# A change to a kernel

A Trainium2 kernel in raw Bass. Each change is traced through the code before it is run; then its result is given, and at the end why.

## The inputs

From the reference program:

~~~python
D_MODEL = 1024
BATCH = 1
SEQ = 512
DEPTH = 2
DEC_BATCH = 8
DEC_SEQ = 8
PAST_LEN = 4096
PAGE_SIZE = 128
HEAD_DIM = 64
H_A = 8
H_B = 8
H_C = D_MODEL // HEAD_DIM
D_A = H_A * HEAD_DIM
D_B = H_B * HEAD_DIM
D_C = H_C * HEAD_DIM
LORA_W = 64
LORA_A = 64
LORA_G = 128
RW_SPLITS = (D_A, 2 * D_A, 3 * D_A, 3 * D_A + LORA_W, 3 * D_A + LORA_W + LORA_A)
RW_COLS = 3 * D_A + LORA_W + LORA_A + LORA_G
FOX_COLS = 3 * D_B + H_B
EVEN_COLS = RW_COLS + FOX_COLS
ODD_COLS = 3 * D_C
D_FF = 4 * D_MODEL
DIL_PAIRS = ((128, 1), (512, 4), (2048, 16))
MAX_WINDOW = max(w for w, _ in DIL_PAIRS)
Q_BLOCK = 128
ROPE_THETA = 10000.0
NORM_EPS = 1e-6
LNX_EPS = 64e-5
ATTN_SCALE = HEAD_DIM ** -0.5
N_EVEN = (DEPTH + 1) // 2
N_ODD = DEPTH // 2
f32 = jnp.float32
kernel_name = "rwkv7_fox_dilated_hybrid_step"
~~~

The reference program's inputs, by name, type and shape:

~~~text
x_prompt: float32 [1, 512, 1024]
x_sample: float32 [8, 8, 1024]
cache_fox_k: float32 [1, 320, 128, 8, 64]
cache_fox_v: float32 [1, 320, 128, 8, 64]
cache_fox_logf: float32 [1, 320, 128, 8]
state_rwkv_wkv: float32 [1, 8, 8, 64, 64]
state_rwkv_shift: float32 [1, 8, 1792]
state_dil_k: float32 [1, 8, 2048, 16, 64]
state_dil_v: float32 [1, 8, 2048, 16, 64]
page_table: int32 [8, 32]
c_prompt: float32 [1, 1024]
c_sample: float32 [8, 1024]
ada_w: float32 [2, 2, 1024, 3072]
ada_b: float32 [2, 2, 3072]
norm_pre: float32 [2, 2, 1024]
norm_post: float32 [2, 2, 1024]
mlp_up: float32 [2, 1024, 4096]
mlp_down: float32 [2, 4096, 1024]
ev_w_in: float32 [1, 1024, 3336]
ev_w_out: float32 [1, 1024, 1024]
rw_mu: float32 [1, 1792]
rw_w0: float32 [1, 512]
rw_w2: float32 [1, 64, 512]
rw_a0: float32 [1, 512]
rw_a2: float32 [1, 64, 512]
rw_g2: float32 [1, 128, 512]
rw_k_k: float32 [1, 512]
rw_k_a: float32 [1, 512]
rw_r_k: float32 [1, 8, 64]
rw_lnx_w: float32 [1, 512]
rw_lnx_b: float32 [1, 512]
fox_b_f: float32 [1, 8]
od_w_in: float32 [1, 1024, 3072]
od_w_out: float32 [1, 1024, 1024]
~~~

## The kernel

This version passes the check below. Parts that the changes do not touch are left out, as marked.

~~~python
from contextlib import ExitStack
import numpy as np
import concourse.bass as bass
from concourse import mybir
P = 128
D = 1024
KC = D // P
NPR = 512
NSEQ, NNEW = 8, 8
NDEC = NSEQ * NNEW
TOK = NPR + NDEC
HALF = TOK // 2
NTILE = NPR // P
HD = 64
DA = 512
RWC, FXC, ODC = 14, 12, 24
# ... lines 17 to 23 left out
NW = 4
BODY = 8
WSCALE = 64.0
# ... lines 27 to 36 left out
def shape_constants():
    i = np.arange(P)
    a, b = i[:, None], i[None, :]
    one = lambda m: m.astype(np.float32)
# ... lines 41 to 86 left out
    odd["cos"] = np.tile(np.cos(ang.astype(np.float64)), (4, 1))
    odd["sin"] = np.tile(np.sin(ang.astype(np.float64)), (4, 1))
# ... lines 89 to 120 left out
    def __init__(self, eng, sem, start=0):
        self.eng, self.sem, self.base, self.n = eng, sem, start, 0
# ... lines 123 to 130 left out
def build_trunk(nc, I, O):
# ... lines 132 to 134 left out
    def sem(name):
        count[0] += 1
        live.append(nc.alloc_semaphore(name=f"{name}_{count[0]}"))
        return live[-1]
    def recycle(mark):
        done = live[mark:]
# ... lines 141 to 143 left out
            def _(pool):
                nc.clear_and_free_semaphores(done)
# ... lines 146 to 151 left out
    def sb(scope, name, shape, dt=F32):
        count[0] += 1
        return scope.enter_context(nc.sbuf_tensor(f"{name}_{count[0]}", shape, dt))
    bank = [top.enter_context(nc.psum_tensor(f"bank{i}", [P, 512], F32)) for i in range(8)]
    flat = lambda t: t[:, :, :].rearrange("p a b -> p (a b)")
    (at_c, _), (at_rw, _), (at_od, _), _ = shape_constants()
    width = lambda at: sum(n for _, n in at.values())
    xT = sb(top, "xT", [P, KC, TOK])
    hT = sb(top, "hT", [P, KC, TOK])
    yT = sb(top, "yT", [P, KC, TOK])
    wring = [sb(top, f"wring{i}", [P, KC, P]) for i in range(NW)]
# ... lines 163 to 184 left out
    w_loaded = [sem(f"w_loaded{i}") for i in range(NW)]
    w_free = sem("w_free")
# ... lines 187 to 193 left out
    segs = [ada[0], (cols_of(I["ev_w_in"][0], RW_COLS), FXC, 1), (cols_of(I["ev_w_in"][0]), RWC, 1), *ada[1:3],
            (cols_of(I["ev_w_out"][0]), 8, 1), (cols_of(I["mlp_up"][0]), 32, 1), (cols_of(I["mlp_down"][0]), 32, 4),
            (cols_of(I["od_w_in"][0]), ODC, 1), ada[3], (cols_of(I["od_w_out"][0]), 8, 1),
            (cols_of(I["mlp_up"][1]), 32, 1), (cols_of(I["mlp_down"][1]), 32, 4)]
# ... lines 198 to 203 stand in the diff
            with eng.Fori(0, loops) as i:
                for s in range(BODY):
                    one(i, lo + s)
            lo += loops * BODY
        for s in range(lo, hi):
            one(0, s)
# ... lines 210 to 216 stand in the diff
                dst = dst.rearrange("p (a b) n -> p a (b n)", a=2)
            eng.dma_start(dst, view(s % parts, i * (BODY // parts) + s // parts)).then_inc(w_loaded[u % NW], 16)
        over_units(eng, lo, hi, one)
    def stream(eng, k):
        load_weights(eng, k, NW, segs[k][1])
# ... lines 222 to 228 stand in the diff
        rows_ok, rows_out, mod_mm, mod_ok = (sem(n) for n in ("rows_ok", "rows_out", "mod_mm", "mod_ok"))
        def group(pe, sub, c):
            g = 6 * subs.index(sub) + c
            pe.wait_ge(rows_out, g + 1)
            for s in range(4 * c, 4 * c + 4):
                unit(pe, sub, s, bank[4 + g % 2])
        def unit(pe, sub, s, out):
            w = wait_weights(pe, ADA[sub], 0, s).rearrange("p (a b) n -> p a (b n)", a=2)
            for g in range(4):
                a, half = g % 2, g // 2
                last = nc.tensor.matmul(out[32 * g:32 * g + 32, 0:256], scT[:, 2 * (s % 4) + a, :], w[:, a, 256 * half:256 * half + 256],
# ... lines 240 to 246 stand in the diff
            g = 6 * i + c
            eng.wait_ge(rows_ok, g + 1)
            if i >= len(modrow) and c == 0:
                eng.wait_ge(mod_mm, i - len(modrow) + 1)
            copy(modrow[i % len(modrow)][:, 2 * P * c:2 * P * c + 2 * P], bank[4 + g % 2][:, 0:2 * P]).then_inc(rows_out, 1)
        def turn_mod(pe, sub):
            i = subs.index(sub)
            pe.wait_ge(rows_out, 6 * i + 6 + 2)
# ... lines 255 to 260 left out
        def finish_mod(dve, sub):
            o, i = 24 * sub, subs.index(sub)
            dve.wait_ge(mod_mm, i + 1)
            for half in range(2):
                for b in range(2):
                    a = o + 2 * half + b
                    nc.vector.tensor_tensor(mod[:, a:o + 24:4, :], bank[6 + i % 2][:, 0:216].rearrange(
                        "p (j b h c) -> p b h j c", b=2, h=2, c=9)[:, b, half],
                        abT[:, a:o + 24:4].unsqueeze(2).to_broadcast([P, 6, 9]), ALU.add).then_inc(mod_ok, 1)
            dve.wait_ge(mod_ok, 6 * i + 4)
            nc.vector.scalar_tensor_tensor(mod[:, o + 8:o + 16, :], mod[:, o + 8:o + 16, :], 1.0,
                                           vec[:, V_PRE + 8 * sub:V_PRE + 8 * sub + 8].unsqueeze(2).to_broadcast([P, 8, 9]),
                                           ALU.add, ALU.mult).then_inc(mod_ok, 1)
# ... lines 274 to 279 left out
    def load_and_turn(decay):
        with ExitStack() as sc:
# ... lines 282 to 287 left out
            cond = conditioning([0], modrow)
# ... lines 289 to 297 left out
            rows = [("rw_mu", V_MU, 14), ("rw_w0", V_W0, 4), ("rw_a0", V_A0, 4), ("rw_k_k", V_KK, 4), ("rw_k_a", V_KA, 4),
# ... lines 299 to 310 left out
            with nc.Block() as block:
                @block.sync
                def _(sp):
                    sp.dma_start(crow[0:1, :], I["c_prompt"]).then_inc(c_in, 16)
                    sp.dma_start(crow[1:9, :], I["c_sample"]).then_inc(c_in, 16)
                    sp.dma_start(cst[:, :], I["cst_common"]).then_inc(cst_in, 16)
                    sp.dma_start(xrow[:, 0:4, :], I["x_prompt"][0].rearrange("(t p) n -> p t n", p=P)).then_inc(x_in, 16)
                    sp.dma_start(xrow[0:NDEC, 4, :], I["x_sample"].rearrange("b t n -> (b t) n")).then_inc(x_in, 16)
                    load_weights(sp, ADA[0], 0, NW)
                    sp.dma_start(pgc[:, :], I["cst_pages"]).then_inc(pg_in, 16)
                    stream(sp, ADA[0])
                @block.tensor
                def _(pe):
# ... lines 324 to 351 left out
                    def turn_pages(g, heads):
# ... lines 353 to 360 left out
                        for h in heads:
                            for b in range(4):
                                rows = slice(32 * b, 32 * b + 32)
# ... lines 364 to 448 left out
                        cond["copy"](dve, nc.vector.tensor_copy, 0, c)
# ... lines 450 to 478 left out
    def split_views(t):
        v = flat(t).bitcast(F16).rearrange("p (m k t) -> p m k t", m=2, t=TOK)
        return v[:, 0], v[:, 1]
# ... lines 482 to 501 left out
    def renorm(sub, add, whole=False, root_known=False):
        high, rest = split_views(yT)
# ... lines 504 to 510 left out
        def on_pe(pe):
            if root_known:
                return
            for k in range(KC):
                pe.wait_ge(squared, k + 1)
                last = ones_sums(pe, bank[6:8], hT[:, k, :], k == 0, k == KC - 1)
            last.then_inc(sum2, 1)
# ... lines 518 to 541 left out
        def on_dve(dve, splits):
# ... lines 543 to 552 left out
            def unit(k):
# ... lines 554 to 575 left out
    def mixed_split():
        high, rest = split_views(hT)
# ... lines 578 to 582 left out
        def on_dve(dve, splits):
            splits()
            for k in range(KC):
                dve.wait_ge(high_ok, k + 1)
                nc.vector.tensor_tensor(rest[:, k, :], yT[:, k, :], high[:, k, :], ALU.subtract).then_inc(rest_ok, 1)
# ... lines 588 to 590 left out
    def project_gated(k, rhs, sub, before=None, sp_last=None):
# ... lines 592 to 594 left out
        def copy_act(act, oc, ps):
            act.wait_ge(acc_ok, oc + 1)
            nc.scalar.activation(sq[:, 0:HALF], ps[:, 0:HALF], ACT.Square, scale=scale).then_inc(sq_a, 1)
            return nc.scalar.mul(yT[:, oc, 0:HALF], ps[:, 0:HALF], mod[:, G + oc, 0:1])
        def copy_dve(dve, oc, ps):
            n = NPR - HALF
            dve.wait_ge(acc_ok, oc + 1)
            nc.vector.tensor_copy(sq[:, HALF:TOK], ps[:, 0:HALF]).then_inc(sq_d, 1)
            dve.wait_ge(sq_d, 2 * oc + 1)
            nc.vector.scalar_tensor_tensor(sq[:, HALF:TOK], sq[:, HALF:TOK], scale * scale, sq[:, HALF:TOK], ALU.mult, ALU.mult).then_inc(sq_d, 1)
            nc.vector.tensor_tensor(dec(yT[:, oc, NPR:TOK]), dec(ps[:, n:HALF]), per_seq(G + oc), ALU.mult).then_inc(smp_d, 1)
            return nc.vector.tensor_scalar(yT[:, oc, HALF:NPR], ps[:, 0:n], mod[:, G + oc, 0:1], None, ALU.mult)
        smp_d = sem("smp_d")
        def on_pool(pool):
            nc.gpsimd.memset(acc[:, :], 0.0).then_inc(acc_ok, 1)
            for oc in range(KC - 1):
# ... lines 611 to 613 left out
                nc.gpsimd.tensor_tensor(acc[:, :], acc[:, :], sq[:, :], ALU.add).then_inc(acc_ok, 1)
# ... lines 615 to 619 left out
            ones_sums(pe, bank[4:6], sq, False, True)
        def after_dve(dve):
            dve.wait_ge(smp_d, KC)
# ... lines 623 to 629 stand in the diff
        between = between or {}
        unit_ok, high_ok, dve_out = sem("unit_ok"), sem("high_ok"), sem("dve_out")
        act_out = act_done or sem("act_out")
        with ExitStack() as sc:
            WH = [sb(sc, f"WH{i}", [P, KC, P], F16) for i in range(2)]
            WL = [sb(sc, f"WL{i}", [P, KC, P], F16) for i in range(2)]
            def with_next(eng, split, evacuate, first, extra, done):
                def one(i, s):
                    split(i, s + 1)
                    evacuate(i, s)
                    if s in extra:
                        extra[s](eng, done)
# ... lines 642 to 650 left out
                if unrolled:
                    for s in range(lo, n - 1):
                        one(0, s)
                else:
                    over_units(eng, lo, n - 1, one)
                evacuate(0, n - 1)
            with nc.Block() as block:
                @block.sync
# ... lines 659 to 671 stand in the diff
                    def chunk(s, c):
                        b = 2 * (s // parts % 2)
                        for m, (w, x) in enumerate(((WH, high), (WH, rest), (WL, high))):
                            for h in range(2):
                                last = nc.tensor.matmul(bank[b + h][:, 0:HALF], w[s % 2][:, c, :],
                                                        x[:, s % parts * KC + c, h * HALF:(h + 1) * HALF],
                                                        start=(s % parts == 0 and c == 0 and m == 0),
                                                        stop=(s % parts == parts - 1 and c == KC - 1 and m == 2))
                        return last
# ... lines 681 to 691 stand in the diff
                        room(0, 1)
                        for c in range(KC):
                            before["ready"](pe, c)
                            for s in range(2):
# ... lines 696 to 702 stand in the diff
                def _(act):
                    act.sem_inc(unit_ok, 2)
                    act.sem_inc(act_out, 2)
                    def split(i, s):
                        w = wait_weights(act, k, i, s)
                        act.wait_ge(unit_ok, i * BODY + (s + 1))
                        nc.scalar.mul(WH[s % 2][:, :, :], w[:, :, :], WSCALE).then_inc(high_ok, 1)
                    def evacuate(i, s):
                        if s % parts < parts - 1:
                            return
                        act.wait_ge(unit_ok, i * BODY + (s + 3))
                        if single:
                            act.wait_ge(act_out, out(i, s) + 2)
                        copy_act(act, out(i, s), bank[2 * (s // parts % 2)]).then_inc(act_out, 1)
                    with_next(act, split, evacuate, before and before["act"], between.get("act", {}), act_out)
                    if after_act:
                        after_act(act)
                @block.vector
# ... lines 721 to 727 stand in the diff
                        if s % parts < parts - 1:
                            return
                        dve.wait_ge(unit_ok, i * BODY + (s + 3))
                        if single:
                            dve.wait_ge(dve_out, out(i, s) + 2)
                        copy_dve(dve, out(i, s), bank[2 * (s // parts % 2) + 1]).then_inc(dve_out, 1)
                    with_next(dve, split, evacuate, before and before["dve"], between.get("dve", {}), dve_out)
# ... lines 735 to 737 left out
                def _(pool):
                    if on_pool:
                        on_pool(pool)
    def project_mixed(k, sub, sp_last=None):
        project_gated(k, split_views(hT), sub, before=mixed_split(), sp_last=sp_last)
    def scaled_copies(dst, scale=1 / WSCALE):
        return (lambda e, oc, ps: nc.scalar.mul(chunk_at(dst, oc, 0, HALF), ps[:, 0:HALF], scale),
                lambda e, oc, ps: nc.vector.tensor_scalar(chunk_at(dst, oc, HALF, TOK), ps[:, 0:HALF], scale, None, ALU.mult))
    def chunk_at(dst, oc, lo, hi):
        return dst[:, ds(oc, 1), lo:hi].rearrange("p a n -> p (a n)")
    def mlp(up, down, sub):
        with ExitStack() as sc:
            uT = sb(sc, "uT", [P, FF // P, TOK])
            high, rest = split_views(uT)
# ... lines 752 to 774 left out
            project_split(up, split_views(yT), act_copy, dve_copy, on_pool=on_pool, act_done=high_a, single=True,
                          before=renorm(sub, True))
            project_gated(down, (high, rest), sub)
    def turn_rows(jobs, extra=None):
        turned, a_out, d_out = sem("row_turned"), sem("row_a"), sem("row_d")
        groups = []
        for src, c0, n, rows in jobs:
# ... lines 782 to 784 left out
        with nc.Block() as block:
            @block.tensor
            def _(pe):
                for g, (src, c0, q, t, rows) in enumerate(groups):
                    if g >= 4:
                        pe.wait_ge(d_out if g % 2 else a_out, (g - 4) // 2 + 1)
                    m = P if t < NTILE else NDEC
                    for j in range(4):
                        last = nc.tensor.transpose(bank[g % 4][0:m, j * P:(j + 1) * P], src[:, c0 + q + j, t * P:t * P + m], ident)
# ... lines 794 to 796 left out
            @block.scalar
            def _(act):
                for g, (src, c0, q, t, rows) in enumerate(groups):
# ... lines 800 to 806 stand in the diff
            def _(dve):
                for g, (src, c0, q, t, rows) in enumerate(groups):
# ... lines 809 to 815 stand in the diff
            def _(sp):
                if extra:
                    extra["sp"](sp, a_out, d_out)
    stored = sem("stored")
    n_stored = [0]
    def store(eng, dst, src):
        n_stored[0] += 1
        eng.dma_start(dst, src).then_inc(stored, 16)
    def all_stored(eng):
        eng.wait_ge(stored, 16 * n_stored[0])
# ... lines 826 to 837 stand in the diff
        rsum, rinv = (sb(scope, n, [P, SR, 2]) for n in ("rsum", "rinv"))
        DG = [t[:, 0:NPR].rearrange("p (t q) -> p t q", q=P) for t in (std, rstd)]
# ... lines 840 to 845 left out
        with nc.Block() as block:
            @block.tensor
            def _(pe):
                def scores(U):
# ... lines 850 to 859 left out
                    for h in range(2 if late_mask is not None else 0):
                        nc.tensor.matmul(scored(U, h)[:, n - P:n], ident, late_mask, start=False, stop=True).then_inc(score_ok, 1)
                def turn(U):
# ... lines 863 to 897 left out
            def _(dve):
                def add_max(U):
# ... lines 900 to 903 left out
                    for h in range(2):
                        dve.wait_ge(score_ok, 2 * U + h + 1)
                        nc.vector.scalar_tensor_tensor(S[U % SR][:, h, 0:n], scored(U, h)[:, 0:n], SCALE, bias_of(2 * pr + h, n),
                                                       ALU.mult, ALU.add).then_inc(add_ok, 1)
# ... lines 908 to 910 left out
                    nc.vector.tensor_reduce(nmx[:, U % SR, :], S[U % SR][:, :, 0:n], AX.X, ALU.max, negate=True).then_inc(max_ok, 1)
                def invert(U):
                    dve.wait_ge(exp_ok, 2 * U + 2)
                    if U >= SR:
# ... lines 915 to 920 stand in the diff
                    nc.vector.tensor_tensor(yT[:, chunk0 + pr, 0:NPR], yT[:, chunk0 + pr, 0:NPR], total[:, :], ALU.mult).then_inc(oc_ok, 1)
                for U in range(NU):
# ... lines 923 to 929 left out
                dve.wait_ge(oc_ok, npairs)
# ... lines 931 to 956 left out
            def _(pool):
                for U in range(NU):
                    pr, qt = divmod(U, 4)
                    pool.wait_ge(inv_ok, U + 1)
                    if qt == 0 and pr:
                        pool.wait_ge(sum_ok, pr)
                    for h in range(2):
                        nc.gpsimd.tensor_scalar(DG[h][:, qt, :], ident, rinv[:, U % SR, h:h + 1], None, ALU.mult).then_inc(dg_ok, 1)
    def attend_past(nt, E, TU, KR, VR, LEAD, chunk0, Q, KNEW, VNEW, load_k, load_v, bias_of, new_bias_of, LANDED=16):
        QB, QH, QL = Q
# ... lines 967 to 983 left out
        with ExitStack() as sc:
# ... lines 985 to 1027 left out
            with nc.Block() as block:
                @block.sync
                def _(sp):
                    for t in range(NT_):
                        if t >= KR:
                            sp.wait_ge(kt_ok, (t - KR + 1) * TU)
                        load_k(sp, t, K[t % KR], k_in[t % KR])
                    for x in range(VR, nt):
                        if x < VR + KR or x in late:
                            take_v(sp, LAST + x)
                @block.gpsimd
                def _(pool):
                    for t in range(NT_):
                        if t % nt == VR - 1:
                            s = t // nt
                            pool.wait_ge(cmx_ok, 2 * s + 2)
                            nc.gpsimd.partition_all_reduce(amx[:, s % 2, :], cmx[:, s % 2, :], P, RMAX).then_inc(amx_ok, 1)
                        x = t - LAST
                        if x < VR or (x >= VR + KR and x not in late):
                            take_v(pool, t)
                @block.tensor
                def _(pe):
                    def turn(n):
# ... lines 1051 to 1150 left out
                def _(dve):
# ... lines 1152 to 1229 left out
                    for vb in range(2 * E):
                        nb = 4 // E
                        for half_ in range(E):
                            for hp in range(2):
                                c, col = chunk0 + 4 * half_, NPR + vb * nb * 8
                                src = bank[vb][64 * hp:64 * hp + 64, :].rearrange("d (b e j r) -> d e j b r", b=nb, e=E, j=4)[:, half_, :, :, 8 * hp:8 * hp + 8]
                                dst = yT[64 * hp:64 * hp + 64, c:c + 4, col:col + nb * 8].rearrange("d j (b q) -> d j b q", b=nb)
                                nc.vector.tensor_copy(dst, src).then_inc(back_out, 1)
                    dve.wait_ge(back_out, 4 * E * E)
    def query_steps(Q, src, halves):
        dst, high, rest = Q
        zero, qb_ok = sem("zero"), sem("qb_ok")
        def on_dve(dve):
# ... lines 1243 to 1245 left out
            for half in range(halves):
                for j in range(4):
                    for hp in range(2):
                        r = slice(64 * hp, 64 * hp + 64)
                        n += 1
                        nc.vector.tensor_scalar(dst[r, half::halves, j, 8 * hp:8 * hp + 8], dec(src[r, 4 * half + j, NPR:TOK]), SCALE, None,
                                                ALU.mult).then_inc(qb_ok, 1)
            dve.wait_ge(qb_ok, n)
            nc.vector.tensor_copy(high[:, :, :, :], dst[:, :, :, :]).then_inc(qb_ok, 1)
            dve.wait_ge(qb_ok, n + 1)
# ... lines 1256 to 1267 stand in the diff
            KNEW = sb(outer, "KNEW", [P, 4, NDEC])
            VNEW = sb(outer, "VNEW", [P, 512])
            nbias = sb(outer, "nbias", [NDEC, NSEQ, 8, 8])
            lfrows = sb(outer, "lfrows", [P, 5, 8])
            with ExitStack() as sc:
                qkvT = sb(sc, "qkvT", [P, FXC, TOK])
                krows = sb(sc, "krows", [P, 5, 512])
                vrows = sb(sc, "vrows", [P, 5, 512])
                lf = std[0:8, :]
                t1, t2 = hT[0:8, 0, :], hT[0:8, 1, :]
                ncum = rstd[0:8, 0:NPR]
                minus = flat(hT)[0:8, 2 * TOK:2 * TOK + 8 * P].rearrange("p (h n) -> p h n", h=8)
                NB = sb(sc, "NB", [P, 8, NPR])
# ... lines 1281 to 1287 stand in the diff
                            last = nc.tensor.matmul(bank[4 + h][0:8, 0:HALF], wf[:, k, :], hT[:, k, h * HALF:(h + 1) * HALF],
                                                    start=(k == 0), stop=(k == KC - 1))
                    last.then_inc(f_mm, 1)
                def f_sum(dve, done):
                    dve.wait_ge(f_mm, 1)
                    for h in range(2):
                        nc.vector.tensor_scalar(lf[:, h * HALF:(h + 1) * HALF], bank[4 + h][0:8, 0:HALF], bf_sb[:, 0:1], None, ALU.add).then_inc(z_ok, 1)
# ... lines 1295 to 1305 left out
                def f_scan(dve, done):
# ... lines 1307 to 1310 left out
                    nc.vector.tensor_tensor_scan(ncum[:, :], C["ones"][0:8, 0:1].to_broadcast([8, NPR]), lf[:, 0:NPR], 0.0, ALU.mult, ALU.add).then_inc(f_d, 1)
                    nc.vector.tensor_scalar(minus[:, :, :], C["sel8"][0:8, :].unsqueeze(2).to_broadcast([8, 8, P]), -1.0, None, ALU.mult).then_inc(f_d, 1)
                def bias_rows(pe, first_head):
                    pe.wait_ge(f_d, 3)
                    if first_head:
                        pe.wait_ge(nb_out, first_head)
                    for h in range(first_head, first_head + 4):
                        nc.tensor.matmul(bank[4 + h % 4][:, :], minus[:, h, :], ncum[:, :], start=True, stop=True).then_inc(nb_mm, 1)
                def bias_out(eng, copy, heads):
                    for h in heads:
                        eng.wait_ge(nb_mm, h + 1)
                        copy(NB[:, h, :], bank[4 + h % 4][:, :]).then_inc(nb_out, 1)
                def take_queries(dve, done):
                    dve.wait_ge(done, 2 + 4)
                    steps(dve)
                def take_keys(dve, done):
                    bias_out(dve, nc.vector.tensor_copy, (1, 3))
# ... lines 1328 to 1334 stand in the diff
                project_split(FOXIN, split_views(yT), *scaled_copies(qkvT), before=first, between=between)
                lt_ok, lt_out, nb_ok, new_c = sem("lt_ok"), sem("lt_out"), sem("nb_ok"), sem("new_c")
                def pe_extra(pe):
                    for t in range(NTILE + 1):
                        m = P if t < NTILE else NDEC
# ... lines 1340 to 1344 left out
                def act_extra(act):
                    nc.scalar.copy(split_views(hT)[0], split_views(yT)[0]).then_inc(moved, 1)
                def dve_extra(dve, a_out):
                    nc.vector.tensor_copy(split_views(hT)[1], split_views(yT)[1]).then_inc(moved, 1)
                    dve.wait_ge(a_out, 3)
                    nc.vector.tensor_copy(VNEW[0:NDEC, :], vrows[0:NDEC, 4, :]).then_inc(new_c, 1)
# ... lines 1351 to 1354 left out
                    nc.vector.tensor_tensor(nbias[:, :, :, :].rearrange("p b h q -> p b h q"),
                                            bank[5][0:NDEC, 0:8].unsqueeze(1).unsqueeze(3).to_broadcast([NDEC, NSEQ, 8, 8]),
                                            C["mask_new"][0:NDEC, :].rearrange("p (b q) -> p b q", b=NSEQ).unsqueeze(2).to_broadcast([NDEC, NSEQ, 8, 8]),
                                            ALU.add).then_inc(new_c, 1)
                def stores(sp, a_out, d_out):
                    sp.wait_ge(a_out, 3)
                    sp.wait_ge(d_out, 2)
                    store_tiles(sp, vrows, O["fox_v_p"], O["fox_v_s"])
                    sp.wait_ge(a_out, 5)
                    sp.wait_ge(d_out, 5)
# ... lines 1365 to 1371 stand in the diff
                    @block.sync
                    def _(sp):
                        all_stored(sp)
            def load_page(cache):
                src = I[cache][0].rearrange("n p h d -> n p (h d)")
                def load(eng, n, dst, done):
                    for a in range(2):
                        page = eng.value_load(pt_sb[0:1, 2 * n + a:2 * n + a + 1], min_val=0, max_val=319)
                        eng.dma_start(dst[a:P:2, :], src[ds(page, 1), :, :].rearrange("a (p e) n -> (a p) (e n)", e=2)).then_inc(done, 16)
                return load
            def bias_of(vs, t0, n):
# ... lines 1383 to 1386 left out
    def rwkv():
        with ExitStack() as sc:
# ... lines 1389 to 1393 left out
            R = {k: rc[:, o:o + n] for k, (o, n) in at_rw.items()}
            S = [sb(sc, f"S{i}", [P, 4, 64]) for i in range(2)]
# ... lines 1396 to 1403 left out
            cond = conditioning([1, 2], [modrow0, later[:, 0:12 * P]])
# ... lines 1405 to 1415 left out
                def _(sp):
                    sp.dma_start(shrow, I["state_rwkv_shift"][0]).then_inc(sh_in, 16)
                    sp.dma_start(rc[:, :], I["cst_rwkv"]).then_inc(rc_in, 16)
                    load_weights(sp, ADA[1], NW, 24)
                    sp.wait_ge(rc_in, 16)
                    sp.wait_ge(l_o, 4)
                    store(sp, O["shift_p"], lst[0:1, :])
                    store(sp, O["shift_s"], lst[1:9, :])
# ... lines 1424 to 1436 left out
                def _(act):
                    act.wait_ge(l_t, 1)
                    for g in range(4):
                        n = 512 if g < 3 else 256
                        nc.scalar.copy(lst[:, g * 512:g * 512 + n], bank[1 + g][0:9, 0:n]).then_inc(l_o, 1)
                    cond["room"](act)
                    for c in range(6):
                        cond["copy"](act, nc.scalar.copy, 1, c)
# ... lines 1445 to 1464 left out
            with nc.Block() as block:
                @block.sync
                def _(sp):
                    load_weights(sp, ADA[2], 0, 8)
                    all_stored(sp)
# ... lines 1470 to 1488 left out
                def _(pe):
                    pe.wait_ge(th, 2)
                    for j, (kind, c) in enumerate(jobs):
# ... lines 1492 to 1494 left out
                        src = (tw, p[64:128, 12, :], tg)[kind]
# ... lines 1496 to 1502 left out
                def _(dve):
                    for c in range(4):
                        nc.vector.tensor_scalar(d[:, 4 + c, :], p[:, 4 + c, :], vec[:, V_KK + c:V_KK + c + 1], None, ALU.mult).then_inc(kk1, 1)
                    dve.wait_ge(kk1, 4)
                    nc.vector.tensor_tensor(e[:, :, 0, :], d[:, 4:8, :], d[:, 4:8, :], ALU.mult).then_inc(kk2, 1)
# ... lines 1508 to 1513 left out
            halves = [(c, h, slice(h * HALF, (h + 1) * HALF)) for c in range(4) for h in range(2)]
# ... lines 1515 to 1517 left out
                def _(sp):
                    load_weights(sp, ADA[2], 8, 24)
                    load_weights(sp, EVOUT, 0, NW)
# ... lines 1521 to 1611 left out
                def _(sp):
                    sp.dma_start(s0v[:, :, :, :], I["state_rwkv_wkv"][0].rearrange("b h v k -> v b h k")).then_inc(s0_in, 16)
# ... lines 1614 to 1917 left out
            with nc.Block() as block:
                @block.sync
                def _(sp):
                    sp.wait_ge(f_d, 4)
                    sp.wait_ge(f_a, 5)
                    store(sp, O["wkv_s"].rearrange("b h v k -> v b h k"), sout.rearrange("p b (h k) -> p b h k", h=8))
                    store(sp, O["wkv_p"].rearrange("h v k -> v h k"), pout.rearrange("p (h k) -> p h k", h=8))
# ... lines 1925 to 2047 left out
                def _(dve):
# ... lines 2049 to 2052 left out
                    def spread(pr, m):
                        src = row[0:NDEC, 0, :] if m == 0 else nU
# ... lines 2055 to 2125 left out
                    for c in range(4):
                        nc.vector.tensor_scalar(y[:, c, new], y[:, c, new], vec[:, V_LW + c:V_LW + c + 1], vec[:, V_LB + c:V_LB + c + 1],
                                                ALU.mult, ALU.add).then_inc(scaled, 1)
                    dve.wait_ge(scaled, 9)
                    nc.vector.tensor_tensor(y[:, :, new], y[:, :, new], bonus[:, :, new], ALU.add).then_inc(plus, 1)
                    dve.wait_ge(plus, 5)
                    nc.vector.tensor_tensor(yT[:, 0:4, new], yT[:, 0:4, new], y[:, :, new], ALU.mult).then_inc(fin, 1)
# ... lines 2133 to 2135 left out
    def dilated():
        with ExitStack() as outer:
            odd_consts = sb(outer, "odd_consts", [P, width(at_od)])
            R = {k: odd_consts[:, o:o + n] for k, (o, n) in at_od.items()}
            QB, QH, QL = [sb(outer, n, [P, 2 * NSEQ, 4, 16], dt) for n, dt in (("QBd", F32), ("QHd", F16), ("QLd", F16))]
            KNEW = sb(outer, "KNEWd", [P, 8, NDEC])
            VNEW = sb(outer, "VNEWd", [P, D])
            oc_in = sem("oc_in")
            def load_consts(sp):
# ... lines 2145 to 2220 stand in the diff
                        all_stored(sp)
            def load_tile(name):
                src = I[name][0].rearrange("b w h d -> b w (h d)")
                early = src.rearrange("b (g r) n -> b g r n", r=16)
                def load(eng, n, dst, done):
                    seq, tile = divmod(n, DILT)
                    if tile < 6:
                        a = early[seq:seq + 1, tile * 16:(tile + 1) * 16, 0:8, :].rearrange("a g r n -> (a g) r n")
                    else:
                        a = src[seq:seq + 1, 1536 + (tile - 6) * P:1536 + (tile - 5) * P, :].rearrange("a w n -> (a w) n")
                    eng.dma_start(dst[:, :], a).then_inc(done, 16)
# ... lines 2232 to 2235 left out
    def add_and_store():
        std1, inv1, scaled, added, turned, row_a, smp_a = (sem(n) for n in ("std1", "inv1", "scaled", "added", "turned", "row_a", "smp_a"))
        with ExitStack() as sc:
            rows = sb(sc, "orows", [P, 5, D])
# ... lines 2240 to 2242 left out
                def _(act):
                    roots(act, bank[4:6], std1)
                    for c in range(KC):
                        act.wait_ge(turned, c + 1)
                        nc.scalar.copy(rows[:, 0:NTILE, c * P:(c + 1) * P], bank[c % 2][:, :].rearrange("p (t n) -> p t n", t=NTILE)).then_inc(row_a, 1)
                        nc.scalar.copy(rows[0:NDEC, NTILE, c * P:(c + 1) * P], bank[2 + c % 2][0:NDEC, 0:P]).then_inc(smp_a, 1)
                @block.vector
                def _(dve):
                    inverse(dve, std1, inv1)
                    add_chunks(dve, scaled, added)
                    dve.wait_ge(added, KC)
# ... lines 2254 to 2264 left out
                def _(sp):
                    for c in range(2, KC + 1, 2):
                        cols = slice((c - 2) * P, c * P)
                        sp.wait_ge(row_a, c)
                        store(sp, out[:, :, cols], rows[:, 0:NTILE, cols])
                        sp.wait_ge(smp_a, c)
                        store(sp, O["y_sample"][:, cols], rows[0:NDEC, NTILE, cols])
                    all_stored(sp)
# ... lines 2273 to 2303 left out
    for name, (_, a) in zip(("cst_common", "cst_rwkv", "cst_odd", "cst_pages"), shape_constants()):
        arrays[f"in_{name}"] = a
        ins[name] = nc.dram_tensor(f"in_{name}", a.shape, F32, kind="ExternalInput").ap()
    for name, shape, _ in _OUTS:
# ... lines 2308 to 2311 left out
~~~

## The check

Each version is built for the chip and then run in the instruction-level simulator with its race detector on. The run must end, and the outputs must be finite and agree with the reference within bounds. A version can fail by a data race, a semaphore race, a deadlock, NaN or inf, wrong values, a read of memory that it has not written, or a refusal by the build. The simulator fills memory that was never written with NaN and refuses most reads of bytes that still belong to an earlier tile.

## Change 1, to the kernel above

~~~diff
--- before.py
+++ after.py
@@ -198,6 +198,12 @@
     ADA, FOXIN, RWIN = (0, 3, 4, 9), 1, 2
     EVOUT, UP0, DOWN0, ODIN, ODOUT, UP1, DOWN1 = 5, 6, 7, 8, 10, 11, 12
     seg_base = [sum(n for _, n, _ in segs[:i]) for i in range(len(segs))]
+    def place(k, s):
+        if k == ODIN and s > 3:
+            return seg_base[ODIN] + 2 * s - 3
+        if k == ADA[3]:
+            return seg_base[ODIN] + min(2 * s + 4, s + 24)
+        return seg_base[k] + s
     def over_units(eng, lo, hi, one):
         loops = (hi - lo) // BODY
         if loops >= 2:
@@ -210,7 +216,7 @@
     def load_weights(eng, k, lo, hi):
         view, _, parts = segs[k]
         def one(i, s):
-            u = seg_base[k] + s
+            u = place(k, s)
             wait_apart(eng, w_free, i * BODY + (u + 1))
             dst = wring[u % NW][:, :, :]
             if k in ADA:
@@ -222,7 +228,7 @@
         if k + 1 < len(segs):
             load_weights(eng, k + 1, 0, NW)
     def wait_weights(pe, k, i, s):
-        u = seg_base[k] + s
+        u = place(k, s)
         pe.wait_ge(w_loaded[u % NW], i * (16 * BODY // NW) + 16 * (u // NW + 1))
         return wring[u % NW]
     def conditioning(subs, modrow):
@@ -240,7 +246,7 @@
                                         start=(s % 4 == 0), stop=(s % 4 == 3), tile_position=(0, 32 * g))
             last.then_inc(w_free, 1)
             if s % 4 == 3:
-                pe.wait_ge(w_free, NW + seg_base[ADA[sub]] + s + 1)
+                pe.wait_ge(w_free, NW + place(ADA[sub], s) + 1)
                 pe.sem_inc(rows_ok, 1)
         def copy_rows(eng, copy, sub, c):
             i = subs.index(sub)
@@ -623,7 +629,7 @@
         project_split(k, rhs, copy_act, copy_dve, after_pe=after_pe, after_dve=after_dve, on_pool=on_pool, before=before, unrolled=True,
                       sp_last=sp_last)
     def project_split(k, rhs, copy_act, copy_dve, after_pe=None, after_act=None, after_dve=None, on_pool=None, on_sp=None, act_done=None, single=False, before=None,
-                      unrolled=False, sp_last=None, between=None):
+                      unrolled=False, sp_last=None, between=None, load=None):
         high, rest = rhs
         _, n, parts = segs[k]
         out = lambda i, s: i * (BODY // parts) + s // parts
@@ -659,13 +665,16 @@
                 def _(sp):
                     if on_sp:
                         on_sp(sp)
-                    stream(sp, k)
+                    if load:
+                        load(sp)
+                    else:
+                        stream(sp, k)
                     if sp_last:
                         sp_last(sp)
                 @block.tensor
                 def _(pe):
                     def room(i, s):
-                        pe.wait_ge(w_free, i * BODY + (NW + seg_base[k] + s + 1))
+                        pe.wait_ge(w_free, i * BODY + (NW + place(k, s) + 1))
                         if s % parts == 0:
                             pe.wait_ge(act_out, out(i, s) + 1)
                             pe.wait_ge(dve_out, out(i, s) + 1)
@@ -681,11 +690,15 @@
                     def one(i, s):
                         room(i, s)
                         for c in range(KC):
+                            if c == KC - 1 and s in pe_within:
+                                if s + 1 < n:
+                                    pe.wait_ge(w_free, NW + place(k, s + 1) + 1)
+                                pe_within[s](pe)
                             last = chunk(s, c)
                         last.then_inc(unit_ok, 1)
                         if s in pe_extra:
-                            pe_extra[s](pe)
-                    pe_extra = between.get("pe", {})
+                            pe_extra[s](pe, act_out, dve_out)
+                    pe_extra, pe_within = between.get("pe", {}), between.get("within", {})
                     if before:
                         before["pe"](pe)
                         room(0, 0)
@@ -696,7 +709,11 @@
                                 last = chunk(s, c)
                                 if c == KC - 1:
                                     last.then_inc(unit_ok, 1)
-                    over_units(pe, 2 if before else 0, n, one)
+                    if unrolled:
+                        for s in range(2 if before else 0, n):
+                            one(0, s)
+                    else:
+                        over_units(pe, 2 if before else 0, n, one)
                     if after_pe:
                         after_pe(pe)
                 @block.scalar
@@ -721,7 +738,7 @@
                 def _(dve):
                     dve.sem_inc(dve_out, 2)
                     def split(i, s):
-                        w = wring[(seg_base[k] + s) % NW]
+                        w = wring[place(k, s) % NW]
                         dve.wait_ge(high_ok, i * BODY + (s + 1))
                         nc.vector.scalar_tensor_tensor(WL[s % 2][:, :, :], w[:, :, :], WSCALE, WH[s % 2][:, :, :], ALU.mult, ALU.subtract).then_inc(w_free, 1)
                     def evacuate(i, s):
@@ -800,7 +817,7 @@
                     if g % 2 == 0:
                         m = P if t < NTILE else NDEC
                         act.wait_ge(turned, g + 1)
-                        nc.scalar.copy(rows[0:m, t, q * P:(q + 4) * P], bank[g % 4][0:m, :]).then_inc(a_out, 1)
+                        nc.scalar.copy(rows(t)[0:m, q * P:(q + 4) * P], bank[g % 4][0:m, :]).then_inc(a_out, 1)
                 if extra:
                     extra["act"](act)
             @block.vector
@@ -809,7 +826,7 @@
                     if g % 2 == 1:
                         m = P if t < NTILE else NDEC
                         dve.wait_ge(turned, g + 1)
-                        nc.vector.tensor_copy(rows[0:m, t, q * P:(q + 4) * P], bank[g % 4][0:m, :]).then_inc(d_out, 1)
+                        nc.vector.tensor_copy(rows(t)[0:m, q * P:(q + 4) * P], bank[g % 4][0:m, :]).then_inc(d_out, 1)
                 if extra:
                     extra["dve"](dve, a_out)
             @block.sync
@@ -826,12 +843,7 @@
     def store_tiles(sp, rows, prompt_out, sample_out):
         store(sp, prompt_out.rearrange("(t p) n -> p t n", p=P), rows[:, 0:NTILE, :])
         store(sp, sample_out, rows[0:NDEC, NTILE, :])
-    def store_rows(rows, prompt_out, sample_out, wait=True):
-        with nc.Block() as block:
-            @block.sync
-            def _(sp):
-                store_tiles(sp, rows, prompt_out, sample_out)
-    def attend_prompt(npairs, qT, kT, vrows, chunk0, bias_of, scope, S, PT, late_mask=None):
+    def attend_prompt(npairs, qT, kT, vrows, chunk0, bias_of, scope, S, PT, late_mask=None, out_room=None):
         NU = 4 * npairs
         SR = len(S)
         nmx = sb(scope, "nmx", [P, SR, 2])
@@ -915,6 +927,8 @@
                         dve.wait_ge(dg_ok, 2 * (U - SR) + 2)
                     nc.vector.reciprocal(rinv[:, U % SR, :], rsum[:, U % SR, :]).then_inc(inv_ok, 1)
                 def out(pr):
+                    if out_room and pr == 0:
+                        out_room(dve)
                     dve.wait_ge(o_ok, pr + 1)
                     nc.vector.tensor_copy(yT[:, chunk0 + pr, 0:NPR], mixed[:, :]).then_inc(scale_ok, 1)
                     dve.wait_ge(scale_ok, pr + 1)
@@ -1256,12 +1270,6 @@
             nc.vector.tensor_tensor(rest[:, :, :, :], dst[:, :, :, :], high[:, :, :, :], ALU.subtract).then_inc(qb_ok, 1)
             dve.wait_ge(qb_ok, n + 2)
         return on_dve
-    def build_queries(Q, src, halves):
-        steps = query_steps(Q, src, halves)
-        with nc.Block() as block:
-            @block.vector
-            def _(dve):
-                steps(dve)
     def fox(decay):
         with ExitStack() as outer:
             QB, QH, QL = [sb(outer, n, [P, NSEQ, 4, 16], dt) for n, dt in (("QB", F32), ("QH", F16), ("QL", F16))]
@@ -1281,7 +1289,7 @@
                 f_mm, z_ok, e_ok, f_d, nb_mm, nb_out, knew = (sem(n) for n in ("f_mm", "z_ok", "e_ok", "f_d", "nb_mm", "nb_out", "knew"))
                 first = renorm(0, False, whole=True, root_known=True)
                 steps = query_steps((QB, QH, QL), qkvT, 1)
-                def f_pe(pe):
+                def f_pe(pe, act_out, dve_out):
                     first["whole"](pe)
                     for k in range(KC):
                         for h in range(2):
@@ -1328,7 +1336,7 @@
                     dve.wait_ge(done, 2 + 8)
                     nc.vector.tensor_copy(KNEW[:, :, :], qkvT[:, 4:8, NPR:TOK]).then_inc(knew, 1)
                     nc.vector.memset(VNEW[NDEC:P, :], 0.0).then_inc(knew, 1)
-                between = {"pe": {4: f_pe, 8: lambda pe: bias_rows(pe, 0), 10: lambda pe: bias_rows(pe, 4)},
+                between = {"pe": {4: f_pe, 8: lambda pe, a, d: bias_rows(pe, 0), 10: lambda pe, a, d: bias_rows(pe, 4)},
                            "act": {5: f_abs, 6: f_exp, 7: f_log, 9: lambda act, done: bias_out(act, nc.scalar.copy, (0, 2)),
                                    10: lambda act, done: bias_out(act, nc.scalar.copy, (4, 6))},
                            "dve": {5: f_sum, 6: take_queries, 7: f_scan, 9: take_keys, 10: lambda dve, done: bias_out(dve, nc.vector.tensor_copy, (5, 7))}}
@@ -1365,7 +1373,7 @@
                     store_tiles(sp, krows, O["fox_k_p"], O["fox_k_s"])
                     sp.wait_ge(lt_out, 2)
                     store_tiles(sp, lfrows, O["fox_logf_p"], O["fox_logf_s"])
-                turn_rows([(qkvT, 8, 4, vrows), (qkvT, 4, 4, krows)], {"pe": pe_extra, "dve": dve_extra, "act": act_extra, "sp": stores})
+                turn_rows([(qkvT, 8, 4, lambda t: vrows[:, t, :]), (qkvT, 4, 4, lambda t: krows[:, t, :])], {"pe": pe_extra, "dve": dve_extra, "act": act_extra, "sp": stores})
                 attend_prompt(4, qkvT[:, 0:4, :], qkvT[:, 4:8, :], vrows, 4, lambda h, n: NB[:, h, 0:n], sc,
                               [sb(sc, f"S{i}", [P, 2, NPR]) for i in range(3)], [sb(sc, f"PT{i}", [P, 2, 13, P]) for i in range(2)], C["causal"])
                 with nc.Block() as block:
@@ -2145,76 +2153,80 @@
                 sp.dma_start(odd_consts[:, :], I["cst_odd"]).then_inc(oc_in, 16)
             with ExitStack() as sc:
                 qkvT = sb(sc, "qkvTd", [P, ODC, TOK])
-                project_split(ODIN, split_views(yT), *scaled_copies(qkvT), on_sp=load_consts, before=renorm(2, True))
-                cond = conditioning([3], [flat(yT)[:, 0:12 * P]])
-                sw_ok, sin_ok, cos_ok, rot = (sem(n) for n in ("sw_ok", "sin_ok", "cos_ok", "rot"))
-                with nc.Block() as block:
-                    @block.sync
-                    def _(sp):
-                        load_weights(sp, ADA[3], NW, 24)
-                        load_weights(sp, ODOUT, 0, NW)
-                    @block.scalar
-                    def _(act):
-                        cond["room"](act)
-                        for c in range(6):
-                            cond["copy"](act, nc.scalar.copy, 3, c)
-                    @block.tensor
-                    def _(pe):
-                        pe.wait_ge(oc_in, 16)
-                        for c in range(16):
-                            if c >= 2:
-                                pe.wait_ge(sin_ok, 2 * (c - 1))
-                            for h in range(2):
-                                last = nc.tensor.matmul(bank[2 * (c % 2) + h][:, 0:HALF], R["swap"], qkvT[:, c, h * HALF:(h + 1) * HALF], start=True, stop=True)
-                            last.then_inc(sw_ok, 1)
-                            if c % 3 == 2:
-                                cond["group"](pe, 3, c // 3)
-                        cond["group"](pe, 3, 5)
-                        cond["turn"](pe, 3)
-                    @block.gpsimd
-                    def _(pool):
-                        pool.wait_ge(oc_in, 16)
-                        for c in range(16):
-                            pool.wait_ge(sw_ok, c + 1)
-                            nc.gpsimd.tensor_tensor(qkvT[:, c, :], qkvT[:, c, :], R["cos"], ALU.mult).then_inc(cos_ok, 1)
-                    @block.vector
-                    def _(dve):
-                        dve.wait_ge(oc_in, 16)
-                        for c in range(16):
-                            dve.wait_ge(sw_ok, c + 1)
-                            t = hT[:, c % 8, :]
-                            if c >= 8:
-                                dve.wait_ge(rot, c - 7)
-                            for h in range(2):
-                                cs_ = slice(h * HALF, (h + 1) * HALF)
-                                nc.vector.tensor_tensor(t[:, cs_], bank[2 * (c % 2) + h][:, 0:HALF], R["sin"][:, cs_], ALU.mult).then_inc(sin_ok, 1)
-                            dve.wait_ge(sin_ok, 2 * c + 2)
-                            dve.wait_ge(cos_ok, c + 1)
-                            nc.vector.tensor_tensor(qkvT[:, c, :], qkvT[:, c, :], t, ALU.add).then_inc(rot, 1)
-                        dve.wait_ge(rot, 16)
-                        cond["finish"](dve, 3)
-                build_queries((QB, QH, QL), qkvT, 2)
+                cond = conditioning([3], [flat(hT)[:, 2 * TOK:2 * TOK + 12 * P]])
+                sw_ok, sin_ok, cos_ok, rot, nw = (sem(n) for n in ("sw_ok", "sin_ok", "cos_ok", "rot", "new_rows"))
+                steps = query_steps((QB, QH, QL), qkvT, 2)
+                def load_both(sp):
+                    rest = sorted([(place(ODIN, s), ODIN, s) for s in range(NW, ODC)] + [(place(ADA[3], s), ADA[3], s) for s in range(24)])
+                    for _, k, s in rest:
+                        load_weights(sp, k, s, s + 1)
+                    load_weights(sp, ODOUT, 0, NW)
+                def modulate(units):
+                    def on_pe(pe):
+                        for s in units:
+                            if s % 4 == 0:
+                                pe.wait_ge(cond["rows_out"], s // 4 + 1)
+                            cond["unit"](pe, 3, s, bank[4 + s // 4 % 2])
+                    return on_pe
+                def swap(c):
+                    def on_pe(pe, act_out, dve_out):
+                        if c == 0:
+                            pe.wait_ge(oc_in, 16)
+                        else:
+                            pe.wait_ge(sin_ok, 2 * c)
+                        pe.wait_ge(act_out, 2 + c + 1)
+                        pe.wait_ge(dve_out, 2 + c + 1)
+                        for h in range(2):
+                            last = nc.tensor.matmul(bank[6 + h][:, 0:HALF], R["swap"], qkvT[:, c, h * HALF:(h + 1) * HALF], start=True, stop=True)
+                        last.then_inc(sw_ok, 1)
+                    return on_pe
+                def rotate(c):
+                    def on_dve(dve, done):
+                        dve.wait_ge(sw_ok, c + 1)
+                        t = hT[:, c % 2, :]
+                        if c >= 2:
+                            dve.wait_ge(rot, c - 1)
+                        for h in range(2):
+                            cs_ = slice(h * HALF, (h + 1) * HALF)
+                            nc.vector.tensor_tensor(t[:, cs_], bank[6 + h][:, 0:HALF], R["sin"][:, cs_], ALU.mult).then_inc(sin_ok, 1)
+                        nc.vector.tensor_tensor(qkvT[:, c, :], qkvT[:, c, :], R["cos"], ALU.mult).then_inc(cos_ok, 1)
+                        dve.wait_ge(sin_ok, 2 * c + 2)
+                        dve.wait_ge(cos_ok, c + 1)
+                        nc.vector.tensor_tensor(qkvT[:, c, :], qkvT[:, c, :], t, ALU.add).then_inc(rot, 1)
+                    return on_dve
+                def take_queries(dve, done):
+                    dve.wait_ge(rot, 16)
+                    steps(dve)
+                def take_keys(dve, done):
+                    nc.vector.tensor_copy(KNEW[:, :, :], qkvT[:, 8:16, NPR:TOK]).then_inc(nw, 1)
+                    nc.vector.memset(VNEW[NDEC:P, :], 0.0).then_inc(nw, 1)
+                def take_group(c):
+                    return lambda act, done: cond["copy"](act, nc.scalar.copy, 3, c)
+                def last_group(act):
+                    cond["copy"](act, nc.scalar.copy, 3, 5)
+                between = {"pe": {c + 2: swap(c) for c in range(16)},
+                           "within": {**{s + 2: modulate([s]) for s in range(21)}, ODC - 1: modulate([21, 22, 23])},
+                           "act": {1: lambda act, done: cond["room"](act), **{4 * c + 5: take_group(c) for c in range(5)}},
+                           "dve": {**{c + 3: rotate(c) for c in range(16)}, 19: take_queries, 20: take_keys}}
+                project_split(ODIN, split_views(yT), *scaled_copies(qkvT), on_sp=load_consts, before=renorm(2, True), unrolled=True,
+                              between=between, load=load_both, after_act=last_group)
                 vrows = sb(sc, "vrowsd", [P, 5, D])
-                turn_rows([(qkvT, 8, 8, vrows)])
-                store_rows(vrows, O["dil_k_p"], O["dil_k_s"])
-                with nc.Block() as block:
-                    @block.sync
-                    def _(sp):
-                        all_stored(sp)
-                turn_rows([(qkvT, 16, 8, vrows)])
-                store_rows(vrows, O["dil_v_p"], O["dil_v_s"])
-                nw = sem("new_rows")
-                with nc.Block() as block:
-                    @block.vector
-                    def _(dve):
-                        nc.vector.tensor_copy(KNEW[:, :, :], qkvT[:, 8:16, NPR:TOK]).then_inc(nw, 1)
-                        nc.vector.memset(VNEW[NDEC:P, :], 0.0).then_inc(nw, 1)
-                        nc.vector.tensor_copy(VNEW[0:NDEC, :], vrows[0:NDEC, 4, :]).then_inc(nw, 1)
-                        dve.wait_ge(nw, 3)
+                krows = flat(yT)[:, 0:4 * D].rearrange("p (t n) -> p t n", t=4)
+                def stores(sp, a_out, d_out):
+                    sp.wait_ge(a_out, 5)
+                    sp.wait_ge(d_out, 5)
+                    store(sp, O["dil_v_p"].rearrange("(t p) n -> p t n", p=P), vrows[:, 0:NTILE, :])
+                    store(sp, O["dil_v_s"], VNEW[0:NDEC, :])
+                    sp.wait_ge(a_out, 10)
+                    sp.wait_ge(d_out, 10)
+                    store(sp, O["dil_k_p"].rearrange("(t p) n -> p t n", p=P), krows)
+                    store(sp, O["dil_k_s"], vrows[0:NDEC, NTILE, :])
+                turn_rows([(qkvT, 16, 8, lambda t: vrows[:, t, :] if t < NTILE else VNEW), (qkvT, 8, 8, lambda t: krows[:, t, :] if t < NTILE else vrows[:, t, :])],
+                          {"pe": lambda pe: cond["turn"](pe, 3), "act": lambda act: None, "dve": lambda dve, a_out: cond["finish"](dve, 3), "sp": stores})
                 spare = flat(hT)
                 S = [spare[:, 3584:4608].rearrange("p (h n) -> p h n", h=2)] + [sb(sc, f"Sd{i}", [P, 2, NPR]) for i in range(2)]
                 PT = [spare[:, 0:26 * P].rearrange("p (h t q) -> p h t q", h=2, t=13), sb(sc, "PTd", [P, 2, 13, P])]
-                attend_prompt(8, qkvT[:, 0:8, :], qkvT[:, 8:16, :], vrows, 0, lambda h, n: R["lc_prompt"][:, NPR - n:NPR], sc, S, PT)
+                attend_prompt(8, qkvT[:, 0:8, :], qkvT[:, 8:16, :], vrows, 0, lambda h, n: R["lc_prompt"][:, NPR - n:NPR], sc, S, PT, out_room=all_stored)
                 with nc.Block() as block:
                     @block.sync
                     def _(sp):
~~~

### Trace

1. The hunks in order.
- `place(k, s)`: new ring index for ODIN and ADA[3]. It is used in `load_weights`, `wait_weights`, `unit`, `room` and `split`, and touches `wring`, `w_loaded` and `w_free`.
- `project_split`: gains `load`, `pe_within`, three-argument PE extras and a PE loop that obeys `unrolled`.
- `turn_rows`: `rows` becomes a function of t.
- `store_rows` and `build_queries` are removed; `attend_prompt` gains `out_room`.
- fox: lambdas are adapted to the new signatures.
- dilated: rope (banks 6 and 7, hT chunks 0 and 1), ADA[3] (banks 4 and 5, modrow in hT), queries and KNEW move into the ODIN block. K rows go to yT, the V tail to VNEW, and the stores overlap `turn_rows`.

2. Is `place` a permutation? ODIN s=0..3 gives 0..3, s=4 gives 5, s=13 gives 23, s=23 gives 43. ADA[3] s=0 gives 4, s=10 gives 24, s=19 gives 42, s=20 gives min(44,44)=44, and s=21..23 gives 45..47. All of 0..47 occur once, and ODOUT starts at 48. `load_both` sorts by place and the first four ODIN units were loaded by the preceding `stream`, so each slot's `w_loaded` count of 16*(u//NW+1) meets its own load.

3. `w_free` now has two producers in one block: DVE in `split` and PE in `unit`. Can a wait be met by the wrong increment? Write places relative to the base.
- First trip: ODIN unit 2 at c=7 waits `w_free` for place(ODIN,3)=3, then ADA 0 increments for place 4. ODIN 4 (place 5) is freed by DVE split(4), which needs `high_ok` 5. ACT split(4) waits `unit_ok` 5, which is unit 2 complete, and that last matmul is issued after ADA 0. The Trainium skill's TensorE page says matmuls complete in program order, so 4 precedes 5.
- Middle: ODIN unit 12 waits place(13)=23, then ADA 10 gives 24; split(14), place 25, needs unit 12.
- Last: unit 22 waits place(23)=43, then ADA 20 gives 44. Unit 23 has no s+1; `room` already waited for 43, and ADA 21..23 follow as 45..47.
The increments are totally ordered, so no wait is ambiguous.

4. Does that extra PE wait deadlock? At unit s, PE waits for split(s+1), which DVE runs in `one(s)` ahead of `evacuate(s)`. It needs unit s-1 and whatever ACT and DVE did in `one(s-1)`. That includes rotate(s-4), which waits for swap(s-4), issued after unit s-2. For s=5, rotate(1) waits for swap(1), after PE unit 3. swap(c) after unit c+2 waits `sin_ok` 2c, that is rotate(c-1) in DVE `one(c+2)`, whose `evacuate(c+2)` needs only unit c+2, already issued. Each dependency points to earlier PE work.
Loads: place p waits for the free of p-4. ADA 0 (4) needs 0 freed, and ADA 23 (47) needs 43, freed before unit 23. No cycle appears.

5. Row groups. ADA 4c..4c+3 run in ODIN units 4c+2..4c+5, and `take_group(c)` is on ACT at 4c+5, after `evacuate`. ADA 0 waits `rows_out` 1, met by `cond["room"]` at ACT s=1. The prologue (lines 642 to 650) is left out, but PE starts its loop at 2 and `split(i, s + 1)` must cover unit 2, so s=1 is the natural first trip. ADA 8 in unit 10 waits `rows_out` 3, which is copy 0, done at s=5. ADA 20 in unit 22 waits 6, which is copy 3 at s=17. `last_group` takes copy 5 after unit 23, giving 8 for `turn_mod`. Banks 4 and 5 thus alternate safely.

6. Rope data. swap(c) waits `act_out` and `dve_out` at c+3. Both start at 2, so evacuation c of qkvT is complete on both halves. Banks 6 and 7 are rewritten only after `sin_ok` 2c. Rotate writes qkvT after `sw_ok`, so the PE read is over. t = hT chunk c%2 is reused after `rot` c-1, the add of c-2. DVE has no own wait on `oc_in`, but PE waited on it before swap(0), and `sw_ok` carries that. `sin_ok` 2c+2 and `cos_ok` c+1 guard the same-engine reads before the add.

7. Do hT and banks 4 to 7 still belong to `renorm`? Its squares sit in hT and its sums in banks 6 and 7. Units 0 and 1 cannot end before `before["ready"]` has passed all eight chunks, which depend on those sums; swap(0) and ADA 0 come in or after unit 2. Lines 554 to 575 are left out, so a late hT read is not visible. Modrow occupies flat columns 1152 to 2687 and the t chunks 0 to 1151: disjoint.

8. Queries and new keys. `take_queries` at 19 waits `rot` 16 (the last rotate is at 18), and `take_keys` at 20 follows on DVE. Nothing waits on `nw` any more. Is KNEW then unordered for later blocks? The old dilated `turn_rows` left its fourth and fifth `d_out` copies unwaited, and the next block's DMA read those rows; that kernel passes, so leaving a Block orders finished compute. KNEW and the VNEW memset get the same ordering.

9. `turn_rows` has 20 groups. After 10, `a_out` and `d_out` are each 5: V is in vrows tiles 0..3 and VNEW[0:64]. The memset covers partitions 64..127, so VNEW is whole. Then K goes to krows (4096 of yT's 4608 columns) and vrows tile 4, a region the V stores do not read. Counts of 10 close the K stores. `turn` writes bank 6, disjoint from banks 0..3; `finish` reads it after `mod_mm`.

10. The krows stores may still be in flight when `attend_prompt` writes yT. `out` for pr 0 first runs `out_room(dve)`, waiting for 16*`n_stored`, the total of every store so far, so no partial count suffices. The S and PT scratch in hT begins a block after modrow was read.

11. Other callers. `project_gated` is now unrolled on PE with i=0: `room`, banks and x slices depend on s alone, so values are unchanged. fox's lambdas and rows functions match the new signatures. `cond["unit"]` and `cond["rows_out"]` come from a return in left-out lines 274 to 279, so their presence is not visible; `unit` being a separate function with an `out` argument fits an exported entry.

12. Weighing. No printed line yields a fault. The riskiest accesses are the shared `w_free` counter, closed by `pe.wait_ge(w_free, NW + place(k, s + 1) + 1)` together with `unit_ok`, and krows in yT, closed by `out_room`. What remains lies in unseen lines: the dictionary keys and any late use of hT by `renorm`. The forecast is a pass.

Verdict before the run: it passes the check (chance of passing: 82 in 100).

### Result

The version passed the check. It also gave the right result on a Trainium2 chip.

## Why change 1 passed

A near version deadlocked:

~~~text
DeadlockException: Deadlock detected!
simulate(): machine quiescent with 12 timeline(s) still parked — deadlock:
  Core 0: PE waits for ACT, ACT waits for PE.
  The program has branches, so an instruction said to be still to come may never run.
  Core 0: PE is stuck at I-27712 (EventSemaphore, just before kernel.py:245): rows_out_378 (Sem109) is 0 and must be >= 1. ACT I-29087 (EventSemaphore, just before kernel.py:726) would add 2, but comes 1 instruction after I-29086, where ACT is stuck; 6 more instructions would add to it.
[cut]
~~~

From that version to this one:

~~~diff
--- before.py
+++ after.py
@@ -2207,5 +2207,5 @@
                 between = {"pe": {c + 2: swap(c) for c in range(16)},
                            "within": {**{s + 2: modulate([s]) for s in range(21)}, ODC - 1: modulate([21, 22, 23])},
-                           "act": {2: lambda act, done: cond["room"](act), **{4 * c + 5: take_group(c) for c in range(5)}},
+                           "act": {1: lambda act, done: cond["room"](act), **{4 * c + 5: take_group(c) for c in range(5)}},
                            "dve": {**{c + 3: rotate(c) for c in range(16)}, 19: take_queries, 20: take_keys}}
                 project_split(ODIN, split_views(yT), *scaled_copies(qkvT), on_sp=load_consts, before=renorm(2, True), unrolled=True,
~~~

The place that breaks most easily is the first ADA[3] unit. In ODIN unit 2, at the last `c`, PE runs `modulate([0])`, which holds at `pe.wait_ge(cond["rows_out"], s // 4 + 1)`, so `rows_out` must reach 1. Only then does PE issue the last `chunk` of unit 2 and raise `unit_ok` to 5.

ACT must therefore open the rows without needing unit 2. `with_next` runs `evacuate(i, s)` before `extra[s]`, and `evacuate` waits `unit_ok` at s + 3. With the key at 1, that wait is 4, which PE units 0 and 1 give from the starting 2. `cond["room"]` then follows.

The near version had the key at 2. `evacuate` of unit 2 needs `unit_ok` 5, while PE needs `rows_out` 1 first. The message fits: PE stuck with `rows_out_378` at 0, and ACT's I-29087, which would add 2, one instruction behind the stuck I-29086. I-29086 is likely the evacuation of unit 2; its cause is cut from the message. The six further adders match the six group copies.

The rule comes from the code: with `parts` 1, as in ODIN, an ACT or DVE extra keyed s runs only after unit s is complete, so it cannot release PE inside unit s.

The trace in hindsight. Step 5 decided it: it names `cond["room"]` at ACT s=1 as what meets `rows_out` 1. It does not set that key against the `unit_ok` wait in `evacuate`, so it does not show why 2 would fail; step 4's search for cycles omits `rows_out`, and step 12 ranks `w_free` and krows instead.

Step 5 is too broad in "ADA 4c..4c+3 run in ODIN units 4c+2..4c+5": for c=5, unit 20 runs in ODIN unit 22 and 21, 22, 23 all in unit 23. It also guesses the first trip from left-out lines. Steps 7 and 11 leave lines unseen; step 8 infers the Block ordering from a passing kernel. The pass and the correct chip result settle the dictionary keys and show no harm from `renorm` or KNEW.

To carry over. When work that waits on another engine is moved inside a unit's accumulation, check that the instruction releasing it sits, in that engine's program order, before any wait for the completion of that same unit.
